# A change to a kernel

A Trainium2 kernel in Tile. Each change is traced through the code before it is run; then its result is given, and at the end why.

## The inputs

From the reference program:

~~~python
D_MODEL = 1024
BATCH = 1
SEQ = 2048
DEPTH = 2
N_MEM = 256
N_MIXERS = 2
N_A = (DEPTH + 1) // 2
N_B = DEPTH // 2
MIX_WIDTH = D_MODEL
MEM_HEADS = 4
MEM_HEAD_DIM = MIX_WIDTH // 4 // MEM_HEADS
MEM_WIDTH = MEM_HEADS * MEM_HEAD_DIM
MIXER_WIDTH = MIX_WIDTH - MEM_WIDTH
GLA_HEADS = 4
GLA_DV = MIXER_WIDTH // GLA_HEADS
GLA_DK = GLA_DV // 2
GLA_HK = GLA_HEADS * GLA_DK
GLA_GATE_RANK = 16
GLA_GATE_TAU = 16.0
GLA_CHUNK = 64
GLA_IN = 2 * GLA_HK + MIXER_WIDTH + GLA_GATE_RANK + MEM_WIDTH + MIX_WIDTH
DIL_GROUPS = ((128, 1), (512, 4), (2048, 16))
DIL_HEADS = 6
DIL_HEAD_DIM = MIXER_WIDTH // DIL_HEADS
DIL_IN = len(DIL_GROUPS) * 3 * MIXER_WIDTH + MEM_WIDTH + MIX_WIDTH
ROPE_THETA = 500000.0
ROPE_DIM = DIL_HEAD_DIM // 4
NORM_EPS = 1e-6
kernel_name = "hybrid_gla_dilated_memxattn"
_drawn_inputs = setup_inputs
def setup_inputs(seed: int = 0) -> dict:
    key = jax.random.key(seed)
    ks = jax.random.split(key, 16)
    f32 = jnp.float32
    nrm = lambda k, shape, scale: jax.random.normal(k, shape, f32) * scale
    return {
        "x": nrm(ks[0], (BATCH, SEQ, D_MODEL), 1.0),
        "mem": nrm(ks[1], (BATCH, N_MEM, D_MODEL), 1.0),
        "mem_norm_w": 1.0 + nrm(ks[2], (D_MODEL,), 0.02),
        "norm_w": 1.0 + nrm(ks[3], (DEPTH, D_MODEL), 0.02),
        "w_memkv": nrm(ks[4], (DEPTH, D_MODEL, 2 * MEM_WIDTH), D_MODEL ** -0.5),
        "w_out": nrm(ks[5], (DEPTH, MIX_WIDTH, D_MODEL), MIX_WIDTH ** -0.5),
        "w_in_a": nrm(ks[6], (N_A, D_MODEL, GLA_IN), D_MODEL ** -0.5),
        "w_gate_up": nrm(ks[7], (N_A, GLA_GATE_RANK, GLA_HK), GLA_GATE_RANK ** -0.5),
        "b_gate": nrm(ks[8], (N_A, GLA_HK), 0.1),
        "gla_norm_w": 1.0 + nrm(ks[9], (N_A, GLA_DV), 0.02),
        "w_in_b": nrm(ks[10], (N_B, D_MODEL, DIL_IN), D_MODEL ** -0.5),
        "final_norm_w": 1.0 + nrm(ks[11], (D_MODEL,), 0.02),
    }
def setup_inputs(seed=0):
    import zlib
    import numpy as np
    out = dict(_drawn_inputs(seed))
    spreads = {}
    factors = {'mem_norm_w': 8.0,
     'norm_w': 3.057,
     'b_gate': 2.872,
     'gla_norm_w': 5.984,
     'final_norm_w': 2.829}
    for name, (base, spread) in spreads.items():
        noise = np.random.default_rng([zlib.crc32(name.encode()), seed]).standard_normal(out[name].shape)
        drawn = base * np.exp(spread * noise) if base else spread * noise
        out[name] = __import__('jax').numpy.asarray(drawn.astype(out[name].dtype))
    for name, factor in factors.items():
        out[name] = (out[name] * factor).astype(out[name].dtype)
    return out
~~~

## The kernel

This version passes the check below. Parts that the changes do not touch are left out, as marked.

~~~python
import math
from contextlib import ExitStack
import concourse.bass as bass
import concourse.tile as tile
from concourse import mybir
F32 = mybir.dt.float32
F32R = mybir.dt.float32r
F16 = mybir.dt.float16
BF16 = mybir.dt.bfloat16
I32 = mybir.dt.int32
AF = mybir.ActivationFunctionType
ALU = mybir.AluOpType
AX = mybir.AxisListType
P = 128
T = 2048
D = 1024
KT = 8
NB = 16
# ... lines 19 to 23 left out
SQ = 2.0 ** -16
SP = 2.0 ** 14
LSP = math.log(SP)
# ... lines 27 to 29 left out
def trunk(ctx, tc, a, out):
    nc = tc.nc
    PE, V, A, G, SY = nc.tensor, nc.vector, nc.scalar, nc.gpsimd, nc.sync
    uid = [0]
    def tl(pool, shape, dt, tag):
        uid[0] += 1
        return pool.tile(shape, dt, name=f"{tag}_{uid[0]}", tag=tag)
    def pool(name, bufs=1, side="left", space=None):
        kw = {"space": space} if space is not None else {"side": side}
        return tc.tile_pool(name=name, bufs=bufs, **kw)
    PS = bass.MemoryType.PSUM
    ps_mm = ctx.enter_context(pool("ps_mm", 2, space=PS))
    ps_tr = ctx.enter_context(pool("ps_tr", 2, space=PS))
# ... lines 43 to 47 left out
    sp = ctx.enter_context(pool("small", 4))
    stg = ctx.enter_context(pool("stg", 1))
# ... lines 50 to 56 left out
    ident = cload("ident", [P, P])
# ... lines 58 to 63 left out
    def col(n=1):
        ncol[0] += n
        return cols[:, ncol[0] - n:ncol[0]]
# ... lines 67 to 74 left out
    def bcast_row(ap, n):
        return bass.AP(tensor=ap.tensor, offset=ap.offset, ap=[[0, P], [1, n]])
    def pow2(dst_s, dst_inv, src, lo, target):
        e = tl(sp, [P, 1], F32, "p2e")
        V.tensor_scalar(out=e, in0=src, scalar1=lo, scalar2=None, op0=ALU.max)
        V.tensor_scalar(out=e.bitcast(I32), in0=e.bitcast(I32), scalar1=0x7F800000,
                        scalar2=None, op0=ALU.bitwise_and)
        V.tensor_scalar(out=dst_inv, in0=e, scalar1=1.0 / target, scalar2=None, op0=ALU.mult)
# ... lines 83 to 87 left out
    def norm_scale(raw, junk, cps, dve_sq=False):
# ... lines 89 to 97 left out
        V.tensor_tensor(out=rb, in0=rm[:, 0:1], in1=rm[:, 1:2], op=ALU.add)
        tot = bank(cps)[:, 0:1]
        PE.matmul(tot, ones, rb, start=True, stop=True)
        s = tl(sp, [P, 1], F32, "ws")
        A.activation(out=s, in_=tot, func=AF.Ln, bias=tiny)
        A.activation(out=s, in_=s, func=AF.Exp, scale=-0.5, bias=lscale)
        V.tensor_scalar(out=s.bitcast(I32), in0=s.bitcast(I32), scalar1=0x7F800000, scalar2=None,
                        op0=ALU.bitwise_and)
        inv = col()
# ... lines 107 to 109 left out
        raw = tl(staging, [P, KT, n], F32, tag)
        for c0, ap in srcs:
# ... lines 112 to 115 left out
        s, inv = norm_scale(raw, [wt[:, 1, 4 * i:4 * i + 4, :].bitcast(BF16) for i in range(2)], cps, dve_sq)
# ... lines 117 to 127 left out
    def rstd_of(ss, n, dim):
        t = tl(sp, [P, n], F32, f"rs{n}")
        A.activation(out=t, in_=ss, func=AF.Ln, scale=1.0 / dim, bias=eps)
        A.activation(out=t, in_=t, func=AF.Exp, scale=-0.5)
        return t
    def rowss(x, junkp):
        j = tl(junkp, [P, D], BF16, "e")
        ss = tl(sp, [P, 1], F32, "ss")
        A.activation(out=j, in_=x, func=AF.Square, accum_out=ss)
# ... lines 137 to 146 left out
        hi, lo = fl[:, :n], fl[:, n:2 * n]
        A.activation(out=hi, in_=src, func=AF.Copy)
# ... lines 149 to 152 left out
    def mm3(o, sh, sl, mh, ml, first, last):
        PE.matmul(o, sh, mh, start=first, stop=False)
        PE.matmul(o, sh, ml, start=False, stop=False)
        PE.matmul(o, sl, mh, start=False, stop=last)
# ... lines 157 to 196 left out
        sc = col()
        V.tensor_scalar(out=sc, in0=iq, scalar1=invs[0], scalar2=0.125 / SQ, op0=ALU.mult, op1=ALU.mult)
        ov = col()
# ... lines 200 to 204 left out
        A.activation(out=q2[:, :, 0, :], in_=tv, func=AF.Copy, scale=SQ)
        V.scalar_tensor_tensor(out=q2[:, :, 1, :], in0=tv, scalar=SQ, in1=q2[:, :, 0, :], op0=ALU.mult,
                               op1=ALU.subtract)
# ... lines 208 to 216 left out
        kk, kl, vm, sc, nsc, ov = mem
        den = tl(sp, [P, 4], F32, "mden")
        mx = tl(sp, [P, 4], F32, "mmx")
        ps = []
# ... lines 221 to 239 left out
        kk, kl, vm, sc, nsc, ov = mem
        ps, den = sd
# ... lines 242 to 255 left out
        V.tensor_scalar(out=den, in0=den, scalar1=ov, scalar2=None, op0=ALU.mult)
        A.activation(out=om, in_=o[:, 256:512], func=AF.Copy)
        V.tensor_tensor(out=om, in0=o[:, 0:256], in1=om, op=ALU.add)
        omv = om.rearrange("p (h d) -> p h d", h=4)
        V.tensor_tensor(out=omv, in0=omv, in1=den.unsqueeze(2).to_broadcast([P, 4, 64]), op=ALU.mult)
    def silu(ps, n, inv, neg, dst, wk, etag="e"):
        e = tl(wk, [P, 512], F32, etag)
        for c0 in range(0, n, 512 if len(inv) == 1 else 256):
            j = c0 // 256
            w = min(n, 512) if len(inv) == 1 else 256
            V.tensor_scalar(out=e[:, c0:c0 + w], in0=ps[:, c0:c0 + w], scalar1=neg[j], scalar2=87.0,
                            op0=ALU.mult, op1=ALU.min)
        A.activation(out=e[:, :n], in_=e[:, :n], func=AF.Exp)
        A.activation(out=e[:, :n], in_=e[:, :n], func=AF.Ln, bias=one1)
        A.activation(out=e[:, :n], in_=e[:, :n], func=AF.Exp, scale=-1.0)
        for c0 in range(0, n, 512 if len(inv) == 1 else 256):
            j = c0 // 256
            w = min(n, 512) if len(inv) == 1 else 256
            V.scalar_tensor_tensor(out=dst[:, c0:c0 + w], in0=ps[:, c0:c0 + w], scalar=inv[j],
                                   in1=e[:, c0:c0 + w], op0=ALU.mult, op1=ALU.mult)
    def neg_of(inv):
        t = col()
        V.tensor_scalar(out=t, in0=inv, scalar1=-1.0, scalar2=None, op0=ALU.mult)
        return t
# ... lines 280 to 282 left out
    x1_d = tl(dram, [T, D], F32, "x1d")
    o_d = [[tl(dram, [P, T], F32, f"od{h}_{g}") for g in range(3)] for h in range(6)]
    st_d = [tl(dram, [2, 3, T], F32, f"std{h}") for h in range(6)]
    f_d = [tl(dram, [4, 3, 512], F32, f"fd{h}") for h in range(6)]
# ... lines 287 to 290 left out
    sg_d = {h: tl(dram, [P, T], F32, f"sgd{h}") for h in range(8)}
    qm_d = [tl(dram, [P, 4, 512], F16, f"qmd{c}") for c in range(4)]
    br_d = [tl(dram, [P, 4, KT, P], F32, f"brd{c}") for c in range(4)]
    pa_ctx = ctx.enter_context(ExitStack())
    wp = pa_ctx.enter_context(pool("wpa", 5))
# ... lines 296 to 298 left out
    def norm_w_scaled(i, p_, apply=True):
# ... lines 300 to 302 left out
        V.tensor_reduce(out=m, in_=nwb, axis=AX.X, op=ALU.max, apply_absolute_value=True)
        s = tl(sp, [P, 1], F32, "ws")
        inv = col()
# ... lines 306 to 310 left out
        V.tensor_scalar(out=nwb, in0=nwb, scalar1=s, scalar2=None, op0=ALU.mult)
        return nwb, inv
    with ExitStack() as c1:
# ... lines 314 to 322 left out
        def lw1(c0, n, spool, tag="stg"):
# ... lines 324 to 363 left out
        V.tensor_reduce(out=bmix, in_=gnw, axis=AX.X, op=ALU.max, apply_absolute_value=True)
        wgu = tl(k0, [96, 384], F32R, "wgu")
        A.activation(out=wgu, in_=wraw, func=AF.Copy)
        V.tensor_tensor(out=wgu[64:96, :], in0=wraw[64:96, :], in1=wgu[64:96, :].bitcast(F32),
                        op=ALU.subtract)
# ... lines 369 to 523 left out
        for b in range(NB):
# ... lines 525 to 551 left out
            if 2 <= b < 7:
                c0 = 1552 if b == 2 else 1808 + (b - 3) * 256
                w2.append(load_w256(w_in_a[:, c0:c0 + 256], invh0, wp, stg if b % 2 else sga))
    ch = ctx.enter_context(ExitStack())
    h2p = ch.enter_context(pool("h2p", 1, "right"))
    h2T = tl(h2p, [P, 2, KT, T], F16, "h2T")
    with ExitStack() as c2:
# ... lines 559 to 565 left out
        V.tensor_scalar(out=bmix, in0=bmix, scalar1=14.0, scalar2=None, op0=ALU.mult)
        bv = tl(sp, [P, 1], F32, "rm")
        V.tensor_scalar(out=bv, in0=kvi[0][1], scalar1=2.0 ** 14, scalar2=None, op0=ALU.mult)
        V.tensor_tensor(out=bmix, in0=bv, in1=bmix, op=ALU.max)
# ... lines 570 to 578 left out
        def a2_gate(hT):
            sg = tl(k1, [P, D], F32, "sg")
# ... lines 581 to 589 left out
            st = tl(sp, [P, 1], F32, "stok")
            it = tl(sp, [P, 1], F32, "itok")
            pow2(st, it, gm, 2.0 ** -40, 2.0 ** 14)
            return sg, st, it
        def a2_branch(b, om, sg, st):
            og = tl(k2, [P, 768], F32, "og")
# ... lines 596 to 601 left out
            def emit(k0, k1_, t):
                hi = bT[:, 0, k0:k1_, :].rearrange("p k n -> p (k n)")
# ... lines 604 to 608 left out
        def a2_out(b, bT, it):
            cj = tl(sp, [P, 4], F32, "cj")
            V.tensor_scalar(out=cj, in0=iwo, scalar1=it, scalar2=None, op0=ALU.mult)
            xt = tl(k1, [P, D], F32, "x")
            SY.dma_start(xt, x[b * P:(b + 1) * P, :])
            for gh in range(2):
                po = bank((ps_o, ps_x)[gh])
                for j in range(2):
                    jj = gh * 2 + j
# ... lines 618 to 623 left out
        def a2_h2(b, xt):
# ... lines 625 to 627 left out
            def emit(k0, k1_, t):
                tv = t.rearrange("p (k n) -> p k n", n=P)
                hi = h2T[:, 0, k0:k1_, b * P:(b + 1) * P]
# ... lines 631 to 644 left out
        gt = a2_gate(hT)
        xt = None
        for b in range(NB):
            bT = a2_branch(b, om, gt[0], gt[1])
            it = gt[2]
            if b + 1 < NB:
                hT, om = a2_q(b + 1)
                gt = a2_gate(hT)
# ... lines 653 to 655 left out
            xt = xo
# ... lines 657 to 659 left out
    def mm_bank():
        turn[0] += 1
        return bank(ps_x if turn[0] % 3 == 0 else ps_mm)
# ... lines 663 to 666 left out
    def gdst(t, g, c):
        if g == 0:
            return t[:, c * 512:(c + 1) * 512]
        f = GROUPS[g][0]
        n = 512 // f
        return t.rearrange("p (f l) -> p f l", f=f)[:, :, c * n:(c + 1) * n]
    c3 = ctx.enter_context(ExitStack())
    wp = c3.enter_context(pool("wpb", 6))
    fsc = {}
    def wbase(u):
        return u[1] * 2304 + u[0] * 256
    def pair_raw(c0s):
        raw = tl(stg, [P, KT, 256], F32, "stg")
        for j, c0 in enumerate(c0s):
            v = w_in_b[:, c0:c0 + P].rearrange("(k p) n -> p k n", p=P)
            for k0 in (0, 4):
                SY.dma_start(raw[:, k0:k0 + 4, j * P:(j + 1) * P], v[:, k0:k0 + 4, :])
        return dict(raw=raw, w=[])
    def pair_norm(d, cps, common=False):
        raw = d["raw"]
        d["w"] = [tl(wp, [P, 2, KT, P], F16, "w") for _ in range(2)]
        rm = tl(sp, [P, 2], F32, "rm")
        for j in range(2):
            A.activation(out=d["w"][j][:, 1].bitcast(BF16), in_=raw[:, :, j * P:(j + 1) * P], func=AF.Square,
                         accum_out=rm[:, j:j + 1])
        n = 1 if common else 2
        rb = tl(sp, [P, n], BF16, f"rb{n}")
        if common:
            V.tensor_tensor(out=rb, in0=rm[:, 0:1], in1=rm[:, 1:2], op=ALU.add)
        else:
            V.tensor_copy(rb, rm)
        tot = bank(cps)[:, 0:n]
        PE.matmul(tot, ones, rb, start=True, stop=True)
        s = tl(sp, [P, n], F32, f"ws{n}")
        A.activation(out=s, in_=tot, func=AF.Ln, bias=tiny)
        A.activation(out=s, in_=s, func=AF.Exp, scale=-0.5, bias=lscale)
        V.tensor_scalar(out=s.bitcast(I32), in0=s.bitcast(I32), scalar1=0x7F800000, scalar2=None,
                        op0=ALU.bitwise_and)
        inv = col(n)
        V.reciprocal(inv, s)
        V.tensor_scalar(out=inv, in0=inv, scalar1=invh1, scalar2=None, op0=ALU.mult)
        d["s"] = [s[:, j * (n - 1):j * (n - 1) + 1] for j in range(2)]
        d["inv"] = [inv[:, j * (n - 1):j * (n - 1) + 1] for j in range(2)]
    def pair_split(d, j):
        w, r = d["w"][j], d["raw"][:, :, j * P:(j + 1) * P]
        A.activation(out=w[:, 0], in_=r, func=AF.Copy, scale=d["s"][j])
        V.scalar_tensor_tensor(out=w[:, 1], in0=r, scalar=d["s"][j], in1=w[:, 0], op0=ALU.mult, op1=ALU.subtract)
    def proj_t(w, c):
        t = mm_bank()
        cs = slice(c * 512, (c + 1) * 512)
# ... lines 717 to 727 stand in the diff
        cv.enter_context(tc.manual_schedule(engines={mybir.EngineType.PE}))
        mc = cv.enter_context(pool("mc", 1))
        mk = cv.enter_context(pool("mk", 1))
        qk_ = cv.enter_context(pool("qkp", 2))
        c2p = cv.enter_context(pool("c2p", 11))
        vv_ = cv.enter_context(pool("vv", 3))
        svp = cv.enter_context(pool("svp", 1))
        H = T // 2
        Ss = {n: tl(svp, [P, 2, 4, H], F16, n) for n in ("S1", "S2", "S4")}
        def c2(shape=(512,)):
            return tl(c2p, [P, *shape], F32, "c2")
        def quad(i, k, hl, ts):
            return h2T[:, hl, 4 * k:4 * k + 4, i * H + ts.start:i * H + ts.stop]
        def sums(ts):
            n = ts.stop - ts.start
            def f32(i, k, eng):
                t = c2((4, n))
                eng.tensor_tensor(out=t, in0=quad(i, k, 0, ts), in1=quad(i, k, 1, ts), op=ALU.add)
                return t
            def split(t, hi, lo, eng):
                A.activation(out=hi, in_=t, func=AF.Copy)
                eng.tensor_tensor(out=lo, in0=t, in1=hi, op=ALU.subtract)
            x21 = f32(1, 0, G)
            s = f32(1, 1, V)
            V.tensor_tensor(out=s, in0=s, in1=x21, op=ALU.add)
# ... lines 753 to 762 left out
        def set_raw(c0):
            raw = tl(stg, [P, KT, 256], F32, "stg")
            v = w_in_b[:, c0:c0 + 256].rearrange("(k p) n -> p k n", p=P)
            for k0 in (0, 4):
                SY.dma_start(raw[:, k0:k0 + 4, :], v[:, k0:k0 + 4, :])
            src = {f"B{r + 1}{q + 1}": raw[:, 4 * r:4 * r + 4, q * P:(q + 1) * P] for r in range(2) for q in range(2)}
            return dict(raw=raw, src=src, w={}, at=0)
        def set_norm(d, cps):
            j = tl(c2p, [P, 4, 256], BF16, "c2")
            d["s"], d["inv"] = norm_scale(d["raw"], [j, j], cps)
            V.tensor_tensor(out=d["inv"], in0=d["inv"], in1=invh1, op=ALU.mult)
        def set_diff(d, n):
            x, y = {"T1": ("B12", "B11"), "T2": ("B22", "T1"), "T3": ("B22", "B12"), "T4": ("B21", "T2")}[n]
            d["src"][n] = c2((4, P))
            G.tensor_tensor(out=d["src"][n], in0=d["src"][x], in1=d["src"][y], op=ALU.subtract)
        def set_split(d):
            n = COMBOS[d["at"]]
            if d["at"] % 2 == 0:
                d["t"] = tl(wp, [P, 2, 2, 4, P], F16, "w")
            w = d["t"][:, d["at"] % 2]
            d["w"][n] = w
            d["at"] += 1
            A.activation(out=w[:, 0], in_=d["src"][n], func=AF.Copy, scale=d["s"])
            V.scalar_tensor_tensor(out=w[:, 1], in0=d["src"][n], scalar=d["s"], in1=w[:, 0], op0=ALU.mult,
                                   op1=ALU.subtract)
        def sblock(w, cc, sc, side, done):
            ts = slice(cc * 512, (cc + 1) * 512)
            ops = {"A11": (0, 0), "A12": (0, 1), "A22": (1, 1), "S3": (1, 0)}
            def product(i, an):
                o = mm_bank()
                wt = w[COMBOS[i]]
                hi, lo = (quad(*ops[an], x, ts) if an in ops else Ss[an][:, x, :, ts] for x in range(2))
# ... lines 795 to 822 left out
        def out_v(u, h, c, t):
            g = u[1]
            vh = tl(vv_, [P, 2, 512], F16, "vh")
            hi, lo = fold(vh[:, 0], g), fold(vh[:, 1], g)
# ... lines 827 to 846 left out
        def out_q(c, pr, t):
# ... lines 848 to 854 left out
            SY.dma_start(qm_d[c][:, 2 * pr:2 * pr + 2], qv)
        onats, qms, sds, msg = {}, {}, {}, {}
        def mem_q(p_):
            if p_ < NB:
                qms[p_] = tl(qk_, [P, 512], F16, "qmT")
                SY.dma_start(qms[p_].rearrange("p (j n) -> p j n", j=4),
                             qm_d[p_ // 4][:, :, (p_ % 4) * P:(p_ % 4 + 1) * P])
        def mem_a(p_):
            sds[p_] = mem_scores(mem1, qms.pop(p_), mk, ("mp", "mpt"), ((mk, "mh0"), (mk, "mh1")))
        def mem_b(p_):
            if p_ % 4 == 0:
                onats[p_ // 4] = [tl(mk, [P, 2, 256], F32, f"om{x}") for x in range(2)]
            mem_pv(mem1, sds.pop(p_), onats[p_ // 4][(p_ % 4) // 2][:, p_ % 2, :], ps_o)
        def mem_gate(c):
            msg[c] = [c2(), c2()]
            for pr in range(2):
                SY.dma_start(msg[c][pr], sg_d[6 + pr][:, c * 512:(c + 1) * 512])
        def mem_out(c):
            for pr in range(2):
                sg = msg[c][pr]
                t2 = bank(ps_tr)
                for p_ in range(4):
                    PE.transpose(t2[:, p_ * P:(p_ + 1) * P],
                                 onats[c][p_ // 2][:, p_ % 2, pr * P:(pr + 1) * P], ident)
# ... lines 879 to 885 stand in the diff
        for j in range(2):
            pair_split(wq, j)
        mem1 = load_mem(1, mc, kvi[1], wq["inv"][0], True)
        cur = set_raw(sets[0][2])
        for n, c in enumerate((2, 0, 1, 3)):
            for pr in range(2):
# ... lines 892 to 961 stand in the diff
    masks = {}
    for nm, n in (("mw", 256), ("mf", P)):
        masks[nm] = tl(cb, [P, n], F32, nm)
        SY.dma_start(masks[nm], a[nm])
    rope = [tl(cb, [P, T // 2], F32, f"rope{x}") for x in range(2)]
    for x in range(2):
        for q in range(2):
# ... lines 969 to 977 stand in the diff
        vt = tl(vp, [P, 4, 2, 4, P], F16, "v")
        SY.dma_start(vt, v_d[u[0], u[1], i])
        return vt
    def rope_pair(ts, c, g, dsts):
        r0 = 64 * (c // 2)
        rt = [rope[x][r0:r0 + 64, (c % 2) * 512:(c % 2 + 1) * 512] for x in range(2)]
        X = tl(bk, [P, 512], F32, "rx")[r0:r0 + 64, :]
        W = tl(bk, [P, 512], F32, "rw")[r0:r0 + 64, :]
        for j in range(2):
            A.activation(out=X[32 * j:32 * j + 32, :], in_=ts[j][0:32, :], func=AF.Copy)
        V.stream_shuffle(W, X, SWAP)
        G.tensor_tensor(out=W, in0=W, in1=rt[1], op=ALU.mult)
        V.tensor_tensor(out=X, in0=X, in1=rt[0], op=ALU.mult)
        for j in range(2):
            V.tensor_tensor(out=ts[j][0:32, :], in0=X[32 * j:32 * j + 32, :], in1=W[32 * j:32 * j + 32, :], op=ALU.add)
        for j in range(2):
            hi = gdst(dsts[j][:, 0, :], g, c)
            A.activation(out=hi, in_=perm(ts[j], g), func=AF.Copy, scale=SQ)
            V.scalar_tensor_tensor(out=gdst(dsts[j][:, 1, :], g, c), in0=perm(ts[j], g), scalar=SQ, in1=hi,
                                   op0=ALU.mult, op1=ALU.subtract)
    def att_scores(hd, step):
# ... lines 999 to 1006 stand in the diff
        ws = []
        at = 0
        slots = []
        for jj, j in enumerate(js):
            w = 2 if j % nb > 0 else 1
            ws.append(w)
            o = s[:, at:at + w * P]
            qs = slice(j * P, (j + 1) * P)
            ks = slice((j + 1 - w) * P, (j + 1) * P)
            mm3(o, q[:, 0, qs], q[:, 1, qs], k_[:, 0, ks], k_[:, 1, ks], True, True)
            slots += [(jj, hf, at // P + hf) for hf in range(w)]
            at += w * P
        at = 0
        for jj, w in enumerate(ws):
            V.tensor_tensor_reduce(out=pm[:, at:at + w * P], in0=s[:, at:at + w * P],
# ... lines 1022 to 1034 stand in the diff
            kb = js[jj] - ws[jj] + 1 + hf
            if ws == [2, 2] and sl == 2:
                runs[-1][2] += 1
            else:
                runs.append([kb, sl, 1, js[jj] % 4])
        if len(runs) == 3 and ws == [2, 2]:
            runs = [runs[0], runs[2], runs[1]]
        hd["pv"][step] = (pth, ptl, runs)
    def att_pv(hd, step):
        u, vt = hd["u"], hd["v"]
        pth, ptl, runs = hd["pv"].pop(step)
        j2 = step % 2
        if j2 == 0:
            hd["ob"] = bank(ps_o)
        ob = hd["ob"]
        for r_, (kb, sl, n, j) in enumerate(runs):
            x, y = (kb // 4, kb % 4) if u[1] == 0 else (kb % 4, kb // 4)
            cs = slice(sl * P, (sl + n) * P)
            mm3(ob[:, j * P:(j + n) * P], vt[:, x, 0, y], vt[:, x, 1, y], pth[:, cs], ptl[:, cs],
# ... lines 1054 to 1089 stand in the diff
            V.tensor_tensor(out=nm[:, g, :], in0=mn, in1=nm[:, g, :], op=ALU.subtract)
        A.activation(out=nm, in_=nm, func=AF.Exp)
        V.tensor_tensor(out=dn, in0=dn, in1=nm, op=ALU.mult)
        V.tensor_tensor(out=mn, in0=dn[:, 0, :], in1=dn[:, 1, :], op=ALU.add)
# ... lines 1094 to 1251 stand in the diff
    c = {}
    c["ident"] = np.eye(P, dtype=f)
    i = np.arange(P)
    c["tri"] = (((i[:, None] >= 64) & (i[:, None] <= i[None, :])).astype(f)
                - ((i[:, None] < 64) & (i[:, None] > i[None, :])).astype(f)) / f(16)
    c["rev"] = (i[:, None] > i[None, :]).astype(f) / f(16)
    c["ind"] = ((i[:, None] // 64) <= np.arange(2)[None, :]).astype(f) / f(16)
    c["cmask"] = (i[:, None] <= i[None, :]).astype(np.int32)
    half = 16
    inv = f(500000.0) ** (-np.arange(half, dtype=f) / f(half))
    tok = np.arange(T)
    ang = tok.astype(f)[None, :] * inv[:, None]
    co, si = np.cos(ang), np.sin(ang)
    tab = np.concatenate([co, co, -si, si], axis=0)
    c["rope"] = np.concatenate([tab[:, :T // 2], tab[:, T // 2:]], axis=0).astype(f)
# ... lines 1267 to 1272 left out
_INS = {
    "x": (T, D), "mem": (NMEM, D), "mem_norm_w": (D,), "norm_w": (2, D), "w_memkv": (2, D, 512),
    "w_out": (2, D, D), "w_in_a": (D, 2832), "w_gate_up": (16, 384), "b_gate": (1, 384),
# ... lines 1276 to 1293 left out
~~~

## The check

Each version is built for the chip and then run in the instruction-level simulator with its race detector on. The run must end, and the outputs must be finite and agree with the reference within bounds. A version can fail by a data race, a semaphore race, a deadlock, NaN or inf, wrong values, a read of memory that it has not written, or a refusal by the build. The simulator fills memory that was never written with NaN and refuses most reads of bytes that still belong to an earlier tile. Tile gives a tile its slot at its first write; tiles of one tag take their slots in the order in which the code first writes them, while other ready work may be reordered; a deadlock over slots is found when the kernel is built. The race detector takes semaphore waits and drains, with what follows from them, as order. Queue order serves between TensorE's matmuls and transposes, except in the row-tile case below; on another engine it does not order a compute instruction's write after an earlier compute instruction's read, whatever the distance. It also counts as data races, when nothing orders them, two engines on one PSUM bank and 32-partition quadrant, reads included; two matmuls from different row tiles of one tiling mode into one bank and quadrant; and two Pool instructions in which different Q7 cores both read or both write the same 16 partitions, the cores being counted from each operand's start partition. A wait on an engine's compute instruction covers its earlier compute instructions. Most reads of SBUF or PSUM bytes last written under another tensor's name are refused, padding included.

## Change 1, to the kernel above

~~~diff
--- before.py
+++ after.py
@@ -717,11 +717,9 @@
         for k in range(KT):
             mm3(t, w[:, 0, k], w[:, 1, k], h2T[:, 0, k, cs], h2T[:, 1, k, cs], k == 0, k == KT - 1)
         return t
-    units = [(hp, g) for hp in range(3) for g in range(3)]
-    heads = [(u, i) for u in units for i in range(2)]
+    heads = [((h // 2, g), h % 2) for h in range(6) for g in (2, 1, 0)]
+    GATE2 = [7680, 7680 + P]
     def head_cols(n):
-        if n == len(heads):
-            return [7680, 7680 + P]
         u, i = heads[n]
         return [wbase(u) + i * P, wbase(u) + 768 + i * P]
     with ExitStack() as cv:
@@ -879,7 +877,7 @@
                 V.tensor_tensor(out=sg, in0=t2, in1=sg, op=ALU.mult)
                 SY.dma_start(br_d[c][:, :, 6 + pr, :], sg.rearrange("p (n t) -> p n t", n=4))
         sets = [("g", 6, 7936)]
-        sets += [("v", (hp, g), wbase((hp, g)) + 1536) for hp in range(3) for g in range(3)]
+        sets += [("v", (hp, g), wbase((hp, g)) + 1536) for hp in range(3) for g in (2, 1, 0)]
         sets += [("g", 0, 7168), ("g", 2, 7424)]
         wq = pair_raw([6912, 7040])
         pair_norm(wq, ps_g, True)
@@ -892,70 +890,69 @@
                 out_q(c, pr, proj_t(wq["w"][pr], c))
                 for x in (((), (0, 1)), ((2,), (3,)))[n][pr] if n < 2 else ():
                     sums(slice(x * P, (x + 1) * P))
-                if n == 1 and pr == 1:
+                if n == 2 and pr == 0:
                     set_norm(cur, ps_g)
-                if n == 2:
-                    for x in (("T1", "T2") if pr == 0 else ("T3", "T4")):
+                if n == 2 and pr == 1:
+                    for x in ("T1", "T2", "T3", "T4"):
                         set_diff(cur, x)
-                    for x in range(3 + pr):
+                    set_split(cur)
+                    set_split(cur)
+                if n == 3:
+                    for x in range(2 + pr):
                         set_split(cur)
+        nxt = set_raw(sets[1][2])
         for x in range(4, 8):
             sums(slice(x * P, (x + 1) * P))
         mem_q(0)
-        nxt = None
+        after = None
         for n, (kind, key, c0) in enumerate(sets):
             if kind == "v":
                 fsc[key] = col()
                 V.tensor_scalar(out=fsc[key], in0=cur["inv"], scalar1=1.0 / SQ, scalar2=None, op0=ALU.mult)
             end = n + 1 == len(sets)
             for cc in range(2):
-                at = n * 2 + cc
-                p_ = at - 1
+                p_ = n * 2 + cc - 1
                 def side(i):
-                    if cc == 0:
-                        if i == 0:
-                            nx[0] = pair_raw(head_cols(0)) if end else set_raw(sets[n + 1][2])
-                        elif i == 4:
-                            (pair_norm if end else set_norm)(nx[0], ps_tr)
-                        elif i == 6 and not end:
-                            set_diff(nx[0], "T1")
-                            set_diff(nx[0], "T2")
-                    elif end:
-                        if i in (1, 3):
-                            pair_split(nx[0], i // 2)
-                    else:
-                        if i == 0:
-                            set_diff(nx[0], "T3")
-                        if i == 2:
-                            set_diff(nx[0], "T4")
-                        if i < 5:
-                            set_split(nx[0])
-                        if i in (2, 4):
-                            set_split(nx[0])
-                    if i == 2:
+                    if cc == 0 and i == 3:
+                        (pair_norm if end else set_norm)(nxt, ps_tr)
+                    if not end:
+                        if cc == 0 and i in (4, 6):
+                            set_diff(nxt, ("T1", "T2")[i // 2 - 2])
+                        if cc == 1:
+                            if i in (0, 2):
+                                set_diff(nxt, ("T3", "T4")[i // 2])
+                            if i < 5:
+                                set_split(nxt)
+                            if i in (1, 3):
+                                set_split(nxt)
+                            if i == 4:
+                                nx[0] = set_raw(sets[n + 2][2]) if n + 2 < len(sets) else pair_raw(GATE2)
+                    elif cc == 0 and i in (5, 6):
+                        pair_split(nxt, i - 5)
+                    elif cc == 1 and i == 0:
+                        nx[0] = pair_raw(head_cols(0))
+                    if i == 4:
                         if 0 <= p_ - 1 < NB:
                             mem_b(p_ - 1)
-                    if i == 3 and 0 <= p_ - 1 < NB and (p_ - 1) % 4 == 3:
-                        mem_gate((p_ - 1) // 4)
-                    if i == 5:
-                        if 0 <= p_ < NB:
-                            mem_a(p_)
-                            mem_q(p_ + 1)
-                    if i == 6 and 0 <= p_ - 1 < NB and (p_ - 1) % 4 == 3:
-                        mem_out((p_ - 1) // 4)
-                nx = [nxt]
+                            if p_ % 4 == 0:
+                                mem_gate(p_ // 4 - 1)
+                    if i == 5 and 0 <= p_ < NB:
+                        mem_a(p_)
+                        mem_q(p_ + 1)
+                    if i == 1 and 1 < p_ < NB + 2 and p_ % 4 == 1:
+                        mem_out(p_ // 4 - 1)
+                nx = [None]
                 def done(h, c, t):
                     if kind == "v":
                         out_v(key, h, c, t)
                     else:
                         out_gate(key + h, c, t)
                 sblock(cur["w"], cc, cur["inv"] if kind == "g" else SQ, side, done)
-                nxt = nx[0]
                 if end:
                     for hl in range(2):
                         SY.dma_start(h2T[:, hl, 0:4, H + cc * 512:H + (cc + 1) * 512],
                                      a21_d[:, hl, :, cc * 512:(cc + 1) * 512])
-            cur = nxt
+            cur, nxt = nxt, nx[0]
     c4 = c3.enter_context(ExitStack())
     c4.enter_context(tc.manual_schedule(engines={mybir.EngineType.PE}))
     cb = c4.enter_context(pool("cb", 1))
@@ -969,9 +966,9 @@
             for y in range(2):
                 SY.dma_start(rope[x][64 * q + 32 * y:64 * q + 32 * y + 32, :], a["rope"][64 * q + 32 * x:64 * q + 32 * x + 32, :])
     gk = c4.enter_context(pool("gk", 1))
-    pk = c4.enter_context(pool("pk", 3))
+    pk = c4.enter_context(pool("pk", 4))
     vp = c4.enter_context(pool("vp", 2))
-    bk = c4.enter_context(pool("bk", 2))
+    bk = c4.enter_context(pool("bk", 1))
     qp = c4.enter_context(pool("qp", 2))
     def load_v(n):
         u, i = heads[n]
@@ -999,8 +996,13 @@
         u = hd["u"]
         nph, nb = GROUPS[u[1]]
         q, k_ = hd["qk"]
-        st, sc, nsc = hd["st"], hd["sc"], hd["nsc"]
+        sc, nsc = hd["sc"], hd["nsc"]
         js = [step * 2, step * 2 + 1]
+        ns = hd["ns"]
+        if js[0] % ns == 0:
+            hd["st"][js[0] // ns] = tl(sp, [P, 2 * ns], F32, f"st{ns}")
+        st = hd["st"][js[0] // ns]
+        jc = js[0] % ns
         s = bank(ps_g)
         mx = tl(sp, [P, 2], F32, "mx")
         pm = tl(pk, [P, 512], F32, "pm")
@@ -1022,13 +1024,13 @@
                                    in1=masks["mw" if w == 2 else "mf"], scale=1.0,
                                    scalar=NEG, op0=ALU.add, op1=ALU.max, accum_out=mx[:, jj:jj + 1])
             at += w * P
-        V.tensor_scalar(out=st[:, js[0]:js[0] + 2], in0=mx, scalar1=nsc, scalar2=LSP, op0=ALU.mult, op1=ALU.add)
+        V.tensor_scalar(out=st[:, jc:jc + 2], in0=mx, scalar1=nsc, scalar2=LSP, op0=ALU.mult, op1=ALU.add)
         at = 0
         for jj, j in enumerate(js):
             p_ = pm[:, at:at + ws[jj] * P]
             at += ws[jj] * P
-            A.activation(out=p_, in_=p_, func=AF.Exp, scale=sc, bias=st[:, j:j + 1],
-                         accum_out=st[:, 16 + j:17 + j])
+            A.activation(out=p_, in_=p_, func=AF.Exp, scale=sc, bias=st[:, jc + jj:jc + jj + 1],
+                         accum_out=st[:, ns + jc + jj:ns + jc + jj + 1])
         pth, ptl = split_P(pm[:, :at], at, tl(pk, [P, 2, 512], F16, "ph"), tl(pk, [P, 8, P], F16, "pt"))
         runs = []
         for jj, hf, sl in slots:
@@ -1054,36 +1056,42 @@
                 j2 == 0 and r_ == 0, j2 == 1 and r_ == len(runs) - 1)
         if j2 == 1:
             j4 = step // 2
-            osb = tl(gk, [P, 512], F32, "osb")
+            osb = tl(*((bk, [P, 512], F32, "rw") if hd["ns"] < 16 and j4 % 2 else (gk, [P, 512], F32, "osb")))
             V.tensor_copy(osb, ob)
-            SY.dma_start(o_d[hd["h"]][u[1]][:, j4 * 512:(j4 + 1) * 512], osb)
-    def att_stats(hd):
-        u, h = hd["u"], hd["h"]
+            if hd["ns"] == 16:
+                SY.dma_start(o_d[hd["h"]][u[1]][:, j4 * 512:(j4 + 1) * 512], osb)
+            else:
+                hd["osb"][j4] = osb
+    def att_stats(hd, x):
+        u, h, ns = hd["u"], hd["h"], hd["ns"]
         g = u[1]
         nph, nb = GROUPS[g]
         t = bank(ps_tr)
-        PE.transpose(t[:32, :P], hd["st"], ident)
-        stT = tl(gk, [32, P], F32, "stT")
+        PE.transpose(t[:2 * ns, :P], hd["st"][x], ident)
+        stT = tl(gk, [32, P], F32, "stT")[0:2 * ns, :]
         n = 16 // nph
-        V.tensor_copy(stT.rearrange("p (r l) -> p r l", r=n), t[:32, :P].rearrange("p (l r) -> p r l", r=n))
+        V.tensor_copy(stT.rearrange("p (r l) -> p r l", r=n), t[:2 * ns, :P].rearrange("p (l r) -> p r l", r=n))
         for s_ in range(2):
-            rows = stT[s_ * 16:(s_ + 1) * 16, :].rearrange("p (r l) -> p r l", r=n)
+            rows = stT[s_ * ns:(s_ + 1) * ns, :].rearrange("p (r l) -> p r l", r=n)
             dv = st_d[h][s_, g, :].rearrange("(r f b l) -> f b r l", r=n, f=nph, b=nb)
-            for p_ in range(nph if g == 1 else 1):
-                if g == 0:
-                    SY.dma_start(dv[0], rows)
-                elif g == 1:
+            if g == 0:
+                SY.dma_start(dv[0][x * ns:(x + 1) * ns], rows)
+            elif g == 1:
+                for p_ in range(nph):
                     SY.dma_start(dv[p_], rows[p_ * 4:(p_ + 1) * 4])
-                else:
-                    SY.dma_start(st_d[h][s_, g, :].rearrange("(q l) -> q l", q=16),
-                                 stT[s_ * 16:(s_ + 1) * 16, :])
-    def gate_prep(hp):
-        nm = tl(gk, [32, 3, P], F32, "nm")
-        dn = tl(gk, [32, 3, P], F32, "dn")
-        for i in range(2):
-            for s_, t in ((0, nm), (1, dn)):
-                SY.dma_start(t[i * 16:(i + 1) * 16], st_d[hp * 2 + i][s_].rearrange("g (q l) -> q g l", q=16))
-        mn = tl(gk, [32, P], F32, "mn")
+            else:
+                SY.dma_start(st_d[h][s_, g, :].rearrange("(q l) -> q l", q=16), stT[s_ * 16:(s_ + 1) * 16, :])
+    def prep_load(h, c=None):
+        n = P if c is None else 32
+        l0 = 0 if c is None else 32 * c
+        nm = tl(gk, [16, 3, P], F32, "nm")[:, :, 0:n]
+        dn = tl(gk, [16, 3, P], F32, "dn")[:, :, 0:n]
+        for s_, t in ((0, nm), (1, dn)):
+            SY.dma_start(t, st_d[h][s_].rearrange("g (q l) -> q g l", q=16)[:, :, l0:l0 + n])
+        return h, c, n, nm, dn
+    def prep_mix(d):
+        h, c, n, nm, dn = d
+        mn = tl(gk, [16, P], F32, "mn")[:, 0:n]
         V.tensor_tensor(out=mn, in0=nm[:, 0, :], in1=nm[:, 1, :], op=ALU.min)
         V.tensor_tensor(out=mn, in0=mn, in1=nm[:, 2, :], op=ALU.min)
         for g in range(3):
@@ -1094,158 +1102,232 @@
         V.tensor_tensor(out=mn, in0=mn, in1=dn[:, 2, :], op=ALU.add)
         V.reciprocal(mn, mn)
         for g in range(3):
-            V.scalar_tensor_tensor(out=nm[:, g, :], in0=nm[:, g, :], scalar=fsc[hp, g][0:32, :], in1=mn,
+            V.scalar_tensor_tensor(out=nm[:, g, :], in0=nm[:, g, :], scalar=fsc[h // 2, g][0:16, :], in1=mn,
                                    op0=ALU.mult, op1=ALU.mult)
-        for i in range(2):
-            fv = f_d[hp * 2 + i].rearrange("c g (q l) -> g q c l", q=16)
-            for g in range(3):
-                SY.dma_start(fv[g], nm[i * 16:(i + 1) * 16, g, :].rearrange("q (c l) -> q c l", c=4))
-    def item_load(hp, c, i):
-        h = hp * 2 + i
+        fv = f_d[h].rearrange("c g (q l) -> g q c l", q=16)
+        for g in range(3):
+            if c is None:
+                SY.dma_start(fv[g], nm[:, g, :].rearrange("q (c l) -> q c l", c=4))
+            else:
+                SY.dma_start(fv[g][:, c], nm[:, g, :])
+    def item_og(h, c, osb=None):
         cs = slice(c * 512, (c + 1) * 512)
         sg = tl(bk, [P, 512], F32, "sg")
         SY.dma_start(sg, sg_d[h][:, cs])
+        og = tl(gk, [P, 3, 512], F32, "og")
+        if h < 5:
+            SY.dma_start(og[:, 0, :], o_d[h][0][:, cs])
+        SY.dma_start(og[:, 1, :].rearrange("p (f l) -> p f l", f=4), gdst(o_d[h][1], 1, c))
+        SY.dma_start(og[:, 2, :].rearrange("p (f l) -> p f l", f=16), gdst(o_d[h][2], 2, c))
+        return h, c, sg, og
+    def item_fb(h, c):
         fb = tl(gk, [P, 3, 16, 32], F32, "fb")
         src = f_d[h][c, 0, :]
         SY.dma_start(fb.rearrange("p g q l -> p (g q l)"),
                      bass.AP(tensor=src.tensor, offset=src.offset, ap=[[0, P], [1, 1536]]))
-        og = tl(gk, [P, 3, 512], F32, "og")
-        SY.dma_start(og[:, 0, :], o_d[h][0][:, cs])
-        SY.dma_start(og[:, 1, :].rearrange("p (f l) -> p f l", f=4), gdst(o_d[h][1], 1, c))
-        SY.dma_start(og[:, 2, :].rearrange("p (f l) -> p f l", f=16), gdst(o_d[h][2], 2, c))
-        return c, h, sg, fb, og
-    def item_mix(it):
-        c, h, sg, fb, og = it
+        return fb
+    def item_mix(it, fb, osb=None):
+        h, c, sg, og = it
+        o0 = og[:, 0, :] if osb is None else osb
         G.tensor_tensor(out=fb[:, 2], in0=og[:, 2, :].rearrange("p (q l) -> p q l", q=16),
                         in1=fb[:, 2], op=ALU.mult)
-        V.tensor_tensor(out=fb[:, 0], in0=og[:, 0, :].rearrange("p (l q) -> p q l", q=16),
+        V.tensor_tensor(out=fb[:, 0], in0=o0.rearrange("p (l q) -> p q l", q=16),
                         in1=fb[:, 0], op=ALU.mult)
         f1v = fb[:, 1].rearrange("p (r f) l -> p r f l", f=4)
         G.tensor_tensor(out=f1v, in0=og[:, 1, :].rearrange("p (f l r) -> p r f l", f=4, r=4),
                         in1=f1v, op=ALU.mult)
         acc = fb[:, 0]
+        V.tensor_tensor(out=acc, in0=acc, in1=fb[:, 2], op=ALU.add)
         V.tensor_tensor(out=acc, in0=acc, in1=fb[:, 1], op=ALU.add)
-        V.tensor_tensor(out=acc, in0=acc, in1=fb[:, 2], op=ALU.add)
         sv = sg.rearrange("p (l q) -> p q l", q=16)
         V.tensor_tensor(out=sv, in0=acc, in1=sv, op=ALU.mult)
         SY.dma_start(br_d[c][:, :, h, :], sg.rearrange("p (n t) -> p n t", n=4))
     NH = len(heads)
-    hds = {}
-    wcur = {0: nxt}
-    live = {}
-    pend = []
-    for s in range(8 * NH + 12):
+    NS = 8 * NH
+    hds, live = {}, {}
+    wg2, wn = cur, nxt
+    gneg2 = [neg_of(wg2["inv"][j]) for j in range(2)]
+    def gate_silu(t, h, c):
+        sg = tl(bk, [P, 512], F32, "sg")
+        silu(t, 512, [wg2["inv"][h - 4]], [gneg2[h - 4]], sg, bk, "rx")
+        SY.dma_start(sg_d[h][:, c * 512:(c + 1) * 512], sg)
+    def scores(at):
+        att_scores(hds[at // 8], at % 8)
+    def pv(at):
+        att_pv(hds[at // 8], at % 8)
+        if at % 8 == 7 and hds[at // 8]["ns"] == 16:
+            att_stats(hds.pop(at // 8), 0)
+    for c in range(4):
+        gate_silu(proj_t(wg2["w"][0], c), 4, c)
+        if c == 1:
+            pair_norm(wn, ps_tr)
+        if c > 1:
+            pair_split(wn, c - 2)
+    preps, items = {}, {}
+    wcur = wn
+    for s in range(NS):
         n, e = divmod(s, 8)
-        at = s - 10
-        if 0 <= at < 8 * NH:
-            att_scores(hds[at // 8], at % 8)
-        at = s - 12
-        if 0 <= at < 8 * NH:
-            att_pv(hds[at // 8], at % 8)
-            if at % 8 == 7:
-                att_stats(hds.pop(at // 8))
-        if n < NH:
-            u, i = heads[n]
-            d = wcur[n]
-            if e == 0:
-                sc = col()
-                V.tensor_scalar(out=sc, in0=d["inv"][0], scalar1=d["inv"][1],
-                                scalar2=(128.0 ** -0.5) / (SQ * SQ), op0=ALU.mult, op1=ALU.mult)
-                hds[n] = dict(u=u, h=u[0] * 2 + i, sc=sc, nsc=neg_of(sc), pv={},
-                              st=tl(sp, [P, 32], F32, "st"),
-                              qk=[tl(qp, [P, 2, T], F16, nm) for nm in ("q", "k")])
-                wcur[n + 1] = pair_raw(head_cols(n + 1))
-            live[e % 2] = proj_t(d["w"][e % 2], e // 2)
-            if e % 2 == 1:
-                rope_pair([live[0], live[1]], e // 2, u[1], hds[n]["qk"])
+        if s >= 10:
+            scores(s - 10)
+        if s >= 13:
+            pv(s - 13)
+        u, i = heads[n]
+        if e == 0:
+            d = wcur
+            sc = col()
+            V.tensor_scalar(out=sc, in0=d["inv"][0], scalar1=d["inv"][1],
+                            scalar2=(128.0 ** -0.5) / (SQ * SQ), op0=ALU.mult, op1=ALU.mult)
+            hds[n] = dict(u=u, h=u[0] * 2 + i, sc=sc, nsc=neg_of(sc), pv={}, st={}, osb={},
+                          ns=16 if n + 1 < NH else 4, qk=[tl(qp, [P, 2, T], F16, nm) for nm in ("q", "k")])
+            if n + 1 < NH:
+                wcur = pair_raw(head_cols(n + 1))
+        live[e % 2] = proj_t(d["w"][e % 2], e // 2)
+        if e % 2 == 1:
+            rope_pair([live[0], live[1]], e // 2, u[1], hds[n]["qk"])
+        if n + 1 < NH:
             if e == 2:
-                pair_norm(wcur[n + 1], ps_tr)
+                pair_norm(wcur, ps_tr)
             elif e in (4, 5):
-                pair_split(wcur[n + 1], e - 4)
-        elif n == NH:
-            d = wcur[n]
-            t = proj_t(d["w"][e % 2], e // 2)
-            sg = tl(bk, [P, 512], F32, "sg")
-            if e == 0:
-                gneg2 = [neg_of(d["inv"][j]) for j in range(2)]
-            silu(t, 512, [d["inv"][e % 2]], [gneg2[e % 2]], sg, bk, "rx")
-            SY.dma_start(sg_d[4 + e % 2][:, e // 2 * 512:(e // 2 + 1) * 512], sg)
-        if e == 5 and n < NH:
+                pair_split(wcur, e - 4)
+        if e == 6:
             hds[n]["v"] = load_v(n)
-        for hp, s0 in ((0, 61), (1, 109)):
-            if s == s0:
-                gate_prep(hp)
-            x = s - s0 - 3
-            if 0 <= x < 32 and x % 4 == 0:
-                pend.append(item_load(hp, x // 8, x // 4 % 2))
-            if 2 <= x < 34 and x % 4 == 2:
-                item_mix(pend.pop(0))
-    gate_prep(2)
-    for it in range(8):
-        item_mix(item_load(2, it // 2, it % 2))
-    c4.close()
-    ch.close()
-    wr = c3.enter_context(pool("wr", 1))
-    gk = c3.enter_context(pool("gk2", 1))
-    def load_wo(j, raw, whl):
-        cs = slice(j % 2 * 256, j % 2 * 256 + 256)
-        hi, lo = whl[0][:, :, cs], whl[1][:, :, cs]
-        SY.dma_start(raw, a["w_out"][1, :, j * 256:(j + 1) * 256].rearrange("(k p) n -> p k n", p=P))
+        h, x = divmod(s - 38, 24)
+        if 0 <= h < 5:
+            step = 4 if h < 4 else 3
+            if x == 0:
+                preps[h] = prep_load(h)
+            if x == 1:
+                prep_mix(preps.pop(h))
+            y, z = divmod(x - 3, step)
+            if 0 <= y < 4 and z == 0:
+                items[y] = (item_og(h, y), item_fb(h, y))
+            y, z = divmod(x - 5, step)
+            if 0 <= y < 4 and z == 0:
+                item_mix(*items.pop(y))
+    WSH = [P, 4, 256]
+    def wo_raw(j, t):
+        SY.dma_start(t, a["w_out"][1, :, j * 256:(j + 1) * 256].rearrange("(k p) n -> p k n", p=P))
+        return t
+    def wo_split(raw, hi, lo):
         A.activation(out=hi, in_=raw, func=AF.Copy)
         V.tensor_tensor(out=lo, in0=raw, in1=hi.bitcast(F32), op=ALU.subtract)
-    WSH = [P, KT, 256]
-    WS2 = [P, KT, 512]
-    wo2 = [(tl(wr, WS2, F32R, "wh0"), tl(wr, WS2, F32R, "wl0"))]
-    load_wo(0, tl(stg, WSH, F32, "stg"), wo2[0])
-    load_wo(1, tl(stg, WSH, F32, "stg"), wo2[0])
-    with ExitStack() as c5:
-        x1v = x1_d.rearrange("(b p) d -> b p d", p=P)
-        ov = out.rearrange("(b p) d -> b p d", p=P)
-        def load_b(p_):
-            bx = tl(fp, [P, 2, D], F32, "w")
-            br = bx[:, 0, :].rearrange("p (k n) -> p k n", k=KT)
-            SY.dma_start(br, br_d[p_ // 4][:, p_ % 4])
-            SY.dma_start(bx[:, 1, :], x1v[p_])
-            bhl = tl(fp, [P, 2, KT, P], F32R, "w")
-            bh, bl = bhl[:, 0], bhl[:, 1]
-            A.activation(out=bh, in_=br, func=AF.Copy)
-            V.tensor_tensor(out=bl, in0=br, in1=bh.bitcast(F32), op=ALU.subtract)
-            return bx[:, 1, :], bh, bl
-        REGP = [(slice(0, 512), 0), (slice(512, 1024), 1)]
-        LASTP = [(slice(0, 512), 0), (slice(512, 768), 1), (slice(768, 1024), 2)]
-        fp = c5.enter_context(pool("fp", 4))
-        nxt = load_b(0)
-        f0 = c5.enter_context(pool("f0", 1, "right"))
-        wo2.append((tl(f0, WS2, F32R, "wh2"), tl(f0, WS2, F32R, "wl2")))
-        for j in (2, 3):
-            load_wo(j, tl(f0, WSH, F32, f"raw{j}"), wo2[1])
-        fw = tl(f0, [P, D], F32, "fw")
-        SY.dma_start(fw, bcast_row(a["final_norm_w"], D))
-        for p_ in range(NB):
-            xt, bh, bl = nxt
-            if p_ + 1 < NB:
-                nxt = load_b(p_ + 1)
-            end = p_ == NB - 1
-            ss = tl(sp, [P, 4], F32, "ss4")
-            e = tl(gk, [P, D], BF16, "e")
-            for cs, ps in (LASTP if end else REGP):
+    last = hds[NH - 1]
+    gt = {}
+    def gate_half(x):
+        c, hf = divmod(x, 2)
+        if hf == 0:
+            gt[c] = mm_bank()
+        w = wg2["w"][1]
+        cs = slice(c * 512, (c + 1) * 512)
+        for k in range(4 * hf, 4 * hf + 4):
+            mm3(gt[c], w[:, 0, k], w[:, 1, k], h2T[:, 0, k, cs], h2T[:, 1, k, cs], k == 0, k == KT - 1)
+        if hf == 1:
+            gate_silu(gt.pop(c), 5, c)
+    raws = {0: wo_raw(0, tl(stg, [P, KT, 256], F32, "stg"))}
+    wo0 = [tl(wp, WSH, F32R, "w") for _ in range(4)]
+    its, fbs, pre = {}, {}, {}
+    for x in range(14):
+        if x < 10:
+            scores(NS - 10 + x)
+        if x < 13:
+            pv(NS - 13 + x)
+        if x < 8:
+            gate_half(x)
+        c, odd = divmod(x - 4, 2)
+        if 0 <= c < 4:
+            if not odd:
+                att_stats(last, c)
+                pre[c] = prep_load(5, c)
+                its[c] = item_og(5, c)
+            else:
+                prep_mix(pre.pop(c))
+                fbs[c] = item_fb(5, c)
+        c, odd = divmod(x - 6, 2)
+        if 0 <= c < 4 and not odd:
+            item_mix(its.pop(c), fbs.pop(c), last["osb"].pop(c))
+        if x in (1, 2):
+            kh = x - 1
+            wo_split(raws[0][:, 4 * kh:4 * kh + 4], wo0[kh], wo0[2 + kh])
+        if x == 2:
+            raws[1] = wo_raw(1, tl(stg, [P, KT, 256], F32, "stg"))
+            wo1 = [tl(qp, [P, KT, 256], F32R, nm) for nm in ("q", "k")]
+        if x in (5, 6):
+            ks = slice(4 * (x - 5), 4 * (x - 4))
+            wo_split(raws[1][:, ks], wo1[0][:, ks], wo1[1][:, ks])
+        if x == 5:
+            raws[2] = wo_raw(2, tl(vp, [P, KT, 256], F32, "v"))
+        if x == 6:
+            raws[3] = wo_raw(3, tl(stg, [P, KT, 256], F32, "stg"))
+        if x == 7:
+            ch.close()
+            f0 = c4.enter_context(pool("f0", 1, "right"))
+            fp = c4.enter_context(pool("fp", 2, "right"))
+            wo2 = [tl(f0, [P, KT, 512], F32R, nm) for nm in ("wh2", "wl2")]
+            x1v = x1_d.rearrange("(b p) d -> b p d", p=P)
+            ov = out.rearrange("(b p) d -> b p d", p=P)
+            fw = tl(wp, [P, D], F32, "w")
+            SY.dma_start(fw, bcast_row(a["final_norm_w"], D))
+            def load_b(p_):
+                bx = tl(fp, [P, 2, D], F32, "bx")
+                br = bx[:, 0, :].rearrange("p (k n) -> p k n", k=KT)
+                SY.dma_start(br, br_d[p_ // 4][:, p_ % 4])
+                SY.dma_start(bx[:, 1, :], x1v[p_])
+                bhl = tl(fp, [P, 2, KT, P], F32R, "bhl")
+                A.activation(out=bhl[:, 0], in_=br, func=AF.Copy)
+                V.tensor_tensor(out=bhl[:, 1], in0=br, in1=bhl[:, 0].bitcast(F32), op=ALU.subtract)
+                return dict(x=bx[:, 1, :], b=bhl, ss=tl(sp, [P, 4], F32, "ss4"), n=0,
+                            e=tl(pk, [P, D], BF16, "pm"))
+            def wcol(k, lo, c0, n):
+                if c0 < 256:
+                    return wo0[2 * lo + k // 4][:, k % 4, c0:c0 + n]
+                if c0 < 512:
+                    return wo1[lo][:, k, c0 - 256:c0 - 256 + n]
+                return wo2[lo][:, k, c0 - 512:c0 - 512 + n]
+            def f_mm(d, parts):
                 t = mm_bank()
-                n = cs.stop - cs.start
-                wh, wl = wo2[cs.start // 512]
-                o0 = cs.start % 512
-                for k in range(KT):
-                    mm3(t[:, :n], bh[:, k, :], bl[:, k, :], wh[:, k, o0:o0 + n], wl[:, k, o0:o0 + n],
-                        k == 0, k == KT - 1)
-                V.tensor_tensor(out=xt[:, cs], in0=t[:, :n], in1=xt[:, cs], op=ALU.add)
-                A.activation(out=e[:, cs], in_=xt[:, cs], func=AF.Square, accum_out=ss[:, ps:ps + 1])
-            tot = tl(sp, [P, 1], F32, "ss")
-            V.tensor_reduce(out=tot, in_=ss[:, :ps + 1], axis=AX.X, op=ALU.add)
-            r = rstd_of(tot, 1, D)
-            for c0 in range(0, D, 512 if end else D):
-                cs = slice(c0, c0 + (512 if end else D))
-                V.scalar_tensor_tensor(out=xt[:, cs], in0=xt[:, cs], scalar=r, in1=fw[:, cs], op0=ALU.mult,
-                                       op1=ALU.mult)
-                SY.dma_start(ov[p_][:, cs], xt[:, cs])
+                lo_, hi_ = parts[0][0], parts[-1][0] + parts[-1][1]
+                for c0, n in parts:
+                    o = t[:, c0 - lo_:c0 - lo_ + n]
+                    for k in range(KT):
+                        mm3(o, d["b"][:, 0, k], d["b"][:, 1, k], wcol(k, 0, c0, n), wcol(k, 1, c0, n),
+                            k == 0, k == KT - 1)
+                cs = slice(lo_, hi_)
+                V.tensor_tensor(out=d["x"][:, cs], in0=t[:, :hi_ - lo_], in1=d["x"][:, cs], op=ALU.add)
+                A.activation(out=d["e"][:, cs], in_=d["x"][:, cs], func=AF.Square,
+                             accum_out=d["ss"][:, d["n"]:d["n"] + 1])
+                d["n"] += 1
+            def f_end(p_, d, w):
+                tot = tl(sp, [P, 1], F32, "ss")
+                V.tensor_reduce(out=tot, in_=d["ss"][:, :d["n"]], axis=AX.X, op=ALU.add)
+                r = rstd_of(tot, 1, D)
+                xt = d["x"]
+                for c0 in range(0, D, w):
+                    cs = slice(c0, c0 + w)
+                    V.scalar_tensor_tensor(out=xt[:, cs], in0=xt[:, cs], scalar=r, in1=fw[:, cs], op0=ALU.mult,
+                                           op1=ALU.mult)
+                    SY.dma_start(ov[p_][:, cs], xt[:, cs])
+            P1, P2 = [(0, 256), (256, 256)], [(512, 512)]
+            fs = {}
+        if x in (8, 9):
+            fs[x - 8] = load_b(x - 8)
+        if x in (9, 10, 11, 12):
+            j, kh = divmod(x - 9, 2)
+            ks = slice(4 * kh, 4 * kh + 4)
+            wo_split(raws[2 + j][:, ks], *(w[:, ks, j * 256:(j + 1) * 256] for w in wo2))
+        if x in (10, 11):
+            f_mm(fs[x - 10], P1)
+    for p_ in range(NB):
+        d = fs.pop(p_)
+        if p_ > 1:
+            f_mm(d, P1)
+        if p_ + 1 < NB and p_ > 0:
+            fs[p_ + 1] = load_b(p_ + 1)
+        if p_ + 1 < NB:
+            f_mm(d, P2)
+        else:
+            f_mm(d, [(512, 256)])
+            f_mm(d, [(768, 256)])
+        f_end(p_, d, D if p_ + 1 < NB else 512)
 def _constants():
     import numpy as np
     f = np.float32
~~~

### Trace

**1. The hunks in order.**
- `heads` is rebuilt head-major with g in (2, 1, 0). `GATE2` replaces the extra `head_cols` case.
- `sets` takes the same g order.
- The first sets use another schedule of `set_norm`, `set_diff` and `set_split`. Raw loads run one set further ahead through stg (one slot). `mem_b`, `mem_gate` and `mem_out` move.
- `pk` goes to 4 slots and `bk` to 1.
- `st` is allocated inside `att_scores` under tags st16 or st4.
- The last head keeps `osb` in SBUF, split over bk "rw" and gk "osb".
- `att_stats` takes a chunk index. `gate_prep` becomes `prep_load` and `prep_mix` per head, and `item_load` becomes `item_og` and `item_fb`.
- The main loop runs `range(NS)`. A 14-trip tail overlaps gate 5, head 5 and the w_out loads. `ch.close()` comes at x = 7, followed by f0 and fp on the right side.

**2. Do the splits ever need a difference not yet made?** The old first-set code made T1 and T2, then did three splits, so `COMBOS[0:3]` need neither T3 nor T4. The new `side` at cc = 1 splits one at i = 0, two at i = 1, one at i = 2 (after `set_diff` of T4), two at i = 3 and one at i = 4. That is seven, and the fourth already has all four differences. The first set splits 2 + 2 + 3 = 7. Both agree with the old totals.

**3. Is stg's single slot safe with the earlier `set_raw`?** At i = 4 the last `set_split(nxt)` stands before `nx[0] = set_raw(...)` in the code, so the old raw's readers precede the new first write. At n = 10, `n + 2 < 12` is false and `pair_raw(GATE2)` is loaded. At n = 11 it becomes `nxt`, is normed at i = 3 and split at i = 5 and 6, and `pair_raw(head_cols(0))` follows at cc = 1. After the loop `cur` is GATE2 and `nxt` is head 0, matching `wg2, wn = cur, nxt`.

**4. Memory gate timing.** `mem_gate(p_ // 4 - 1)` runs at p_ = 4, 8, 12, 16, after `mem_b(p_ - 1)`. `mem_out` runs at p_ = 5, 9, 13, 17, and p_ reaches 22. All four chunks are covered. The inner lines of `sblock` and `sums` are left out, so the c2 slot count cannot be formed.

**5. Per-chunk statistics of the last head.** For g = 0, n = 16 and `dv[0]` is [b 16, r 16, l 8] at address r·128 + b·8 + l. Chunk x writes b = 4x to 4x+3, which is columns 32x to 32x+31 of each 128. `prep_load(5, c)` reads `[:, :, 32c:32c+32]`, exactly that. Groups 2 and 1 of head 5 finish earlier. `fv[g][:, c]` is [16, 32], like `nm[:, g, :]`.

**6. The tail's order.** Head 17's scores, step k, fall at x = 2 + k, and its pv at x = 5 + k. `att_stats(last, c)` at x = 4 + 2c has st[c] from x = 2 + 2c and 3 + 2c. `item_mix` at x = 6 + 2c has `osb[c]`, made at the same x earlier in the body. These close.

**7. Can bk "sg" with one slot deadlock?** `item_og(5,0)` takes sg at x = 4, and `gate_silu` of chunk 2 wants it at x = 5, while the release comes with `item_mix` at x = 6. Only PE is in manual order. That mix needs the transpose of x = 4 and the pv of x = 6, both ahead of `gate_half(6)` on PE. VectorE, ScalarE and DMA work that is ready may pass the blocked write. No cycle shows.

**8. Right-side space and slots.** h2T holds 2·8·2048·2 = 65,536 bytes. f0 takes 2·16,384 and fp takes 2·(8,192 + 8,192), together 65,536. `gate_half(7)`, the last h2T reader, is before `ch.close()`. In wp, `wg2["w"][1]`, four wo0 tiles and fw fill 6 slots of 4 KiB. The wo1 tiles fit q and k at 8 KiB each.

**9. Does every br_d slab get written?** `load_b` reads `br_d[p_ // 4][:, p_ % 4]`, all eight k. Slabs 6 and 7 come from `mem_out`. Slabs 0 to 4 should come from the main loop and slab 5 from the tail. NH = 18 and NS = 144, so s runs 0 to 143.

With `h, x = divmod(s - 38, 24)`:
- h = 0 covers s = 38 to 61. Its last pv is at 13 + 16 + 7 = 36, so prep at 38 has its data. Loads at x = 3, 7, 11, 15 and mixes at x = 5, 9, 13, 17 all happen.
- h = 3 covers s = 110 to 133 and is also complete.
- h = 4 starts at s = 134, so x ends at 143 - 134 = 9.

**10. Head 4 by hand.** `step = 4 if h < 4 else 3` gives 3. Loads by `divmod(x - 3, 3)` fall at x = 3, 6, 9, 12. Mixes by `divmod(x - 5, 3)` fall at x = 5, 8, 11, 14.
- Chunk 0 is mixed at s = 139 and chunk 1 at s = 142.
- Chunk 2 is loaded at s = 143 and would be mixed at s = 145, outside the loop.
- Chunk 3 would be loaded at s = 146.

**11. Does anything finish them later?** The tail uses `its`, `fbs` and `pre`, and calls `prep_load(5, c)`, `item_og(5, c)` and `item_mix(its.pop(c), ...)`. `items` is never popped again. The only other visible write to br_d is `mem_out`, to slabs 6 and 7. So `br_d[2][:, :, 4, :]` and `br_d[3][:, :, 4, :]` have no writer.

**12. Who reads them.** `load_b(8)` to `load_b(15)` run `SY.dma_start(br, br_d[p_ // 4][:, p_ % 4])` and fetch k = 4 of those tiles. The bytes were never written and hold NaN. The copy to `bhl`, the matmuls and the output rows from 1024 on depend on them. No schedule avoids it.

**13. `f_mm` with two groups in one bank.** `P1` finishes columns 0 to 255 before the second group's start. The Trainium skill's PSUM page says `first_mm` clears bits and leaves data, so the finished half stays.

**14. Weighing.** The only certain fault is head 4's missing chunks 2 and 3. The possible slot troubles of steps 4 and 7 show no cycle in the printed lines. The forecast is a read of never-written DRAM in `load_b(8)`. The same fault could also be reported as NaN, its direct consequence.

Verdict before the run: it reads memory that it has not written, or goes out of bounds (chance of passing: 4 in 100).

### Result

The version produced NaN or inf.

~~~text
NonfiniteError: brd2_102_190 has 16384 nan elements, 12.5%
~~~

## Trying a fix

Steps 9 to 12 found it. The message's brd2 is `br_d[2]`; 16384 is P times P, one of eight slabs (12.5%) of the slice that `load_b(8)` reads: k = 4. The tail must mix chunk 2 and load and mix chunk 3, which also fills `br_d[3]`.

~~~diff
--- before.py
+++ after.py
@@ -1232,4 +1232,8 @@
         if x < 13:
             pv(NS - 13 + x)
+        if x in (1, 3):
+            item_mix(*items.pop(2 + x // 2))
+        if x == 2:
+            items[3] = (item_og(4, 3), item_fb(4, 3))
         if x < 8:
             gate_half(x)
~~~

Chunk 2, loaded at s = 143, is mixed at x = 1; chunk 3 is loaded at x = 2 and mixed at x = 3. Both mixes stand before the gate's next use of the single "sg" slot and before `item_og(5, 0)`. They need no TensorE work and no new tag or space. Every slab then has a writer. What remains is a second fault in the tail or the final stage that the NaN hid, such as a race or wrong values. Chance of passing: 85 in 100.

The patched version passed the check.

The run confirms that the missing slabs were the fault and that the NaN hid no second one; the patched version was not run on a chip. The patch cures it: head 4 gets its missing writers, and no part of the change is given up. Its last mixes now lie in the tail, in front of the gate's work. What `load_b(8)` reads is the slice `br_d[2][:, 0]`, a quarter of the tile.

## Why change 1 failed

The deciding rule comes from the code: a `divmod` slot inside `range(NS)` runs only if its s is at most 143, and `items` was popped nowhere else. The NaN is the simulator's fill for bytes never written. The kernel before the change mixed heads 4 and 5 in `for it in range(8)` after its loop, so its loop end could drop no chunk of them.

A chip would be harmed: output rows from 1024 on would take whatever DRAM held (not run).

The trace in hindsight. The cause was reached; steps 9 to 12 decided it and hold. The report came as NaN, which step 14 allowed as "its direct consequence", rather than as a refused read.

The result also settles that no slot deadlock stopped the build, the doubt of step 7, and that the left-out c2 count of step 4 did not stop it either. The trace named no second fault, and the patched version showed none.

To carry over. When work is spread over the iterations of a shortened loop by `divmod` offsets, compute the last iteration's offset for the last item, and check that every chunk of the buffer read afterwards has been written by then or in the tail.
